# A change to a kernel

A Trainium2 kernel in Tile. Each change is traced through the code before it is run; then its result is given, and at the end why.

## The inputs

From the reference program:

~~~python
D_MODEL = 2048
BATCH = 1
SEQ = 512
DEPTH = 1
H_A = 8
DQK_A = 128
DV_A = 256
D_A = H_A * DV_A
QK_A = H_A * DQK_A
CHUNK = 64
CONV_K = 4
H_B = 16
D_NOPE = 128
D_ROPE = 64
D_HQK = D_NOPE + D_ROPE
D_VB = 128
D_B = H_B * D_VB
Q_LORA = 512
KV_LORA = 512
Q_BLOCK = 128
ROPE_THETA = 10000.0
EPS = 1e-6
NEG_INF = -1e30
SPLIT_SIZES = (QK_A, QK_A, D_A, D_A, H_A, H_A, D_A, Q_LORA, KV_LORA, D_ROPE, D_B, D_MODEL, D_MODEL)
N_IN = sum(SPLIT_SIZES)
kernel_name = "hybrid_mlstm_mla_gated_block"
_drawn_inputs = setup_inputs
def setup_inputs(seed: int = 0) -> dict:
    key = jax.random.key(seed)
    ks = jax.random.split(key, 16)
    f32 = jnp.float32
    def nrm(k, shape, scale):
        return jax.random.normal(k, shape, f32) * scale
    x = nrm(ks[0], (BATCH, SEQ, D_MODEL), 1.0)
    positions = (jax.random.randint(ks[1], (BATCH, 1), 0, 1024, dtype=jnp.int32)
                 + jnp.arange(SEQ, dtype=jnp.int32)[None, :])
    norm_g = 1.0 + nrm(ks[2], (DEPTH, D_MODEL), 0.02)
    w_in = nrm(ks[3], (DEPTH, D_MODEL, N_IN), D_MODEL ** -0.5)
    kb1, kb2 = jax.random.split(ks[4])
    gate_bias = jnp.concatenate([nrm(kb1, (DEPTH, H_A), 0.1),
                                 jnp.linspace(3.0, 6.0, H_A, dtype=f32)[None, :] + nrm(kb2, (DEPTH, H_A), 0.1)], axis=-1)
    conv_w = nrm(ks[5], (DEPTH, CONV_K, 2 * QK_A), CONV_K ** -0.5)
    mlstm_norm_g = 1.0 + nrm(ks[6], (DEPTH, D_A), 0.02)
    w_a = nrm(ks[7], (DEPTH, D_A, D_MODEL), D_A ** -0.5)
    q_lat_g = 1.0 + nrm(ks[8], (DEPTH, Q_LORA), 0.02)
    kv_lat_g = 1.0 + nrm(ks[9], (DEPTH, KV_LORA), 0.02)
    w_uq = nrm(ks[10], (DEPTH, Q_LORA, H_B * D_HQK), Q_LORA ** -0.5)
    w_ukv = nrm(ks[11], (DEPTH, KV_LORA, H_B * (D_NOPE + D_VB)), KV_LORA ** -0.5)
    q_norm_g = 1.0 + nrm(ks[12], (DEPTH, D_HQK), 0.02)
    k_norm_g = 1.0 + nrm(ks[13], (DEPTH, D_HQK), 0.02)
    w_b = nrm(ks[14], (DEPTH, D_B, D_MODEL), D_B ** -0.5)
    w_out = nrm(ks[15], (DEPTH, D_MODEL, D_MODEL), D_MODEL ** -0.5)
    return {"x": x, "positions": positions, "norm_g": norm_g, "w_in": w_in, "gate_bias": gate_bias,
            "conv_w": conv_w, "mlstm_norm_g": mlstm_norm_g, "w_a": w_a, "q_lat_g": q_lat_g,
            "kv_lat_g": kv_lat_g, "w_uq": w_uq, "w_ukv": w_ukv, "q_norm_g": q_norm_g,
            "k_norm_g": k_norm_g, "w_b": w_b, "w_out": w_out}
def setup_inputs(seed=0):
    import zlib
    import numpy as np
    out = dict(_drawn_inputs(seed))
    spreads = {}
    factors = {'norm_g': 7.557,
     'mlstm_norm_g': 8.0,
     'q_lat_g': 8.0,
     'kv_lat_g': 8.0,
     'q_norm_g': 8.0,
     'k_norm_g': 8.0}
    for name, (base, spread) in spreads.items():
        noise = np.random.default_rng([zlib.crc32(name.encode()), seed]).standard_normal(out[name].shape)
        drawn = base * np.exp(spread * noise) if base else spread * noise
        out[name] = __import__('jax').numpy.asarray(drawn.astype(out[name].dtype))
    for name, factor in factors.items():
        out[name] = (out[name] * factor).astype(out[name].dtype)
    return out
~~~

## The kernel

This version passes the check below. Parts that the changes do not touch are left out, as marked.

~~~python
# ... lines 1 to 6 stand in the diff
from concourse import mybir
from concourse._compat import with_exitstack
F32 = mybir.dt.float32
F32R = mybir.dt.float32r
BF16 = mybir.dt.bfloat16
I32 = mybir.dt.int32
AF = mybir.ActivationFunctionType
ALU = mybir.AluOpType
AX = mybir.AxisListType
P = 128
S = 512
T = S // P
D = 2048
KD = D // P
EPS = 1e-6
MASKED = -1e30
H_A, DK_A, DV_A = 8, 128, 256
H_B, DN, DR, DVB = 16, 128, 64, 128
DHQ = DN + DR
LORA = 512
KL = LORA // P
OFF_QA, OFF_KA, OFF_VA, OFF_OA, OFF_IF, OFF_ZA = 0, 1024, 2048, 4096, 6144, 6160
# ... lines 29 to 35 stand in the diff
    ctx: ExitStack,
    tc: tile.TileContext,
    x, positions, norm_g, w_in, gate_bias, conv_w, mlstm_norm_g, w_a,
    q_lat_g, kv_lat_g, w_uq, w_ukv, q_norm_g, k_norm_g, w_b, w_out,
    ident_c, tri_c, mask_c, freq_c,
    out,
):
    nc = tc.nc
    V, A, G, PE, SP = nc.vector, nc.scalar, nc.gpsimd, nc.tensor, nc.sync
    cst = ctx.enter_context(tc.tile_pool(name="cst", bufs=1))
    sp = ctx.enter_context(tc.tile_pool(name="sp", bufs=4))
    tp = ctx.enter_context(tc.tile_pool(name="tp", bufs=NB_T))
    pa = ctx.enter_context(tc.tile_pool(name="pa", bufs=NB_ACC, space=bass.MemoryType.PSUM))
    pb = ctx.enter_context(tc.tile_pool(name="pb", bufs=NB_AUX, space=bass.MemoryType.PSUM))
    dp = ctx.enter_context(tc.tile_pool(name="dp", bufs=1, space=bass.MemoryType.DRAM))
    cst.tile([P, 168], F32, tag="pad", name="pad")
    pools = {}
    def open_pool(name, side="left"):
        guard = tc.tile_pool(name=name, bufs=1, side=side, reuse_waits="tile")
        pools[name] = (guard, guard.__enter__())
        return pools[name][1]
    def close_pool(name):
        pools.pop(name)[0].__exit__(None, None, None)
    uid = [0]
    def nm(s):
        uid[0] += 1
        return f"{s}_{uid[0]}"
# ... lines 63 to 65 left out
    def big(shape, dt, name):
        p, n = big_pool[name in EARLY and len(big_pool) > 1]
        return p.tile(shape, dt, tag="big", name=nm(name), bufs=n)
    def tmp(n, name, dt=F32):
        return tp.tile([P, 516], dt, tag="tmp", name=nm(name))[:, :n]
    def small(shape, name, bufs=None):
        return sp.tile(shape, F32, tag=name, name=nm(name), bufs=bufs)
    def acc():
        return pa.tile([P, 512], F32, tag="acc", name=nm("acc"))
    def aux():
        return pb.tile([P, 512], F32, tag="aux", name=nm("aux"))
    def f32(ap):
        return ap.bitcast(F32)
    def split(dst_hi, dst_lo, src):
        hi = A.copy(dst_hi, src)
        lo = V.tensor_tensor(dst_lo, src, f32(dst_hi), ALU.subtract)
        return hi, lo
    def split_scaled(dst_hi, dst_lo, src, scale):
        A.activation(dst_hi, src, AF.Copy, scale=scale)
        V.scalar_tensor_tensor(dst_lo, src, scale, f32(dst_hi), ALU.mult, ALU.subtract)
    def mm3(ps, lh, ll, rh, rl, start, stop):
        PE.matmul(ps, lh, rh, start=start, stop=False)
        PE.matmul(ps, lh, rl, start=False, stop=False)
        PE.matmul(ps, ll, rh, start=False, stop=stop)
# ... lines 90 to 104 left out
    def behind_weights():
        return tc.issue_after(low[0].ins)
    def load_w(src, col, width, kn, first=0):
        per = max(1, 512 // width)
        hi = lo = None
        for i in range(kn):
            k = (i + first) % kn
            if k % per == 0:
                wp = wpool[0]
                raw = wp.tile([P, per, width], F32, tag="raw", name=nm("raw"), bufs=NB_RAW)
                loads[0] = SP.dma_start(
                    raw,
                    src[k * P:(k + per) * P, col:col + width].rearrange("(r p) c -> p r c", p=P),
                )
                hi = wp.tile([P, per, width], F32R, tag="whi", name=nm("whi"), bufs=NB_W)
                lo = wp.tile([P, per, width], F32R, tag="wlo", name=nm("wlo"), bufs=NB_L)
                with ExitStack() as held:
                    if hold[0]:
                        hold[0] -= 1
                        behind_parts(held)
                    low[0] = split(hi, lo, raw)[1]
            yield hi[:, k % per, :], lo[:, k % per, :]
    later = []
# ... lines 128 to 130 left out
    def proj_tok(weights, width, lhs, kn, evac):
        ps = [acc() for _ in range(T)]
        for k, (wh, wl) in enumerate(weights):
            lh, ll = lhs(k)
            for t in range(T):
                mm3(ps[t][:, :width], lh[:, t * P:(t + 1) * P], ll[:, t * P:(t + 1) * P], wh, wl,
                    k == 0, k == kn - 1)
            run_later()
            if k < kn - 1:
                yield T * 3 * width
        for t in range(T):
            evac(t, ps[t][:, :width])
        yield T * 3 * width
    def proj_ch(weights, nsub, rhs, kn, evac):
        ps = [acc() for _ in range(nsub)]
        for k, (wh, wl) in enumerate(weights):
            rh, rl = rhs(k)
            for s in range(nsub):
                mm3(ps[s], wh[:, s * P:(s + 1) * P], wl[:, s * P:(s + 1) * P], rh, rl,
                    k == 0, k == kn - 1)
            run_later()
            if k < kn - 1:
                yield nsub * 3 * S
        for s in range(nsub):
            evac(s, ps[s])
        yield nsub * 3 * S
    def drain(gen):
        for _ in gen:
            pass
    def weave(main, filler):
        for want in main:
            while want > 0:
                got = next(filler, None)
                if got is None:
                    break
                want -= got
    sap = open_pool("sap")
    h8p = open_pool("h8p", "right")
# ... lines 169 to 182 left out
    H8 = KD // 2
    hN, a11, sh, sl, whole = {}, [], [], [], {}
    def make_h(k):
        xr = x_in.pop(k)
        ps = aux()
        for t in range(T):
            PE.transpose(ps[:, t * P:(t + 1) * P], xr[:, t, :], ident)
        hi = hp.tile([P, S], F32R, tag=f"hh{k}", name=nm("hh"))
        lo = hp.tile([P, S], F32R, tag=f"hl{k}", name=nm("hl"))
# ... lines 192 to 213 left out
    def evac_c(g):
        def evac(t, ps):
            q, kv = cq_d[t // 2][:, t % 2, :], ckv_d[t // 2][:, t % 2, :]
            cc = tmp(368, "cc")
            copy = A.copy(cc, ps)
            if g == 2:
                copies.append(copy)
            if g == 0:
                A.dma_start(q[:, 0:368], cc)
            elif g == 1:
                A.dma_start(q[:, 368:512], cc[:, 0:144])
                A.dma_start(kv[:, 0:224], cc[:, 144:368])
            else:
                A.dma_start(kv[:, 224:512], cc[:, 0:288])
                V.tensor_copy(misc[:, t, :], ps[:, 288:368])
        return evac
    def load_c(col, gates):
        wp, n = wpool[0], 352 if gates else 368
        for k in range(KD):
            raw = wp.tile([P, 384], F32, tag="raw", name=nm("raw"), bufs=NB_RAW - 1)
            loads[0] = SP.dma_start(raw[:, :n], w_in[k * P:(k + 1) * P, col:col + n])
            hi = wp.tile([P, 384], F32R, tag="whi", name=nm("whi"), bufs=NB_W)
            lo = wp.tile([P, 384], F32R, tag="wlo", name=nm("wlo"), bufs=NB_L)
# ... lines 237 to 240 left out
    drain(proj_tok(load_c(OFF_C, False), 368, get_h, KD, evac_c(0)))
# ... lines 242 to 252 left out
        ps = aux()
# ... lines 254 to 259 left out
    def build(j):
# ... lines 261 to 264 left out
        def parts():
# ... lines 266 to 270 left out
            hi = h8p.tile([P, S], F32R, tag=f"h8h{j}", name=nm("h8h"))
            lo = h8p.tile([P, S], F32R, tag=f"h8l{j}", name=nm("h8l"))
# ... lines 273 to 283 left out
        def split_sums():
            for spill in spills:
                SP.dma_start(*spill)
            hi = sap.tile([P, 4, 256], F32R, tag=f"sh{j}", name=nm("sh"))
            lo = sap.tile([P, 4, 256], F32R, tag=f"sl{j}", name=nm("sl"))
# ... lines 289 to 308 left out
    cw = const([P, KD, 4], F32, "cw")
# ... lines 310 to 324 left out
    ] + [(cw[:, :, j], conv_w[0, j, :].rearrange("(k p) -> p k", p=P)) for j in range(4)]
    for _ in proj_tok(load_c(OFF_C + 368, False), 368, get_h, KD, evac_c(1)):
        with tc.issue_after(loads[0].ins):
            for _ in range(2):
                if small_loads:
                    SP.dma_start(*small_loads.pop(0))
    G.tensor_scalar(mgh, mgh, 0.5, None, ALU.mult)
    latT = [[], []]
    def latent(i, src, gain):
        c = [big([P, 2, 512], F32, "c") for _ in range(2)]
        for n in range(2):
            SP.dma_start(c[n], src[n])
        yield
        for k in range(KL):
            ps = aux()
            for t in range(T):
                PE.transpose(ps[:, t * P:(t + 1) * P], c[t // 2][:, t % 2, k * P:(k + 1) * P], ident)
            lt = big([P, 2, S], F32R, "lat")
            split_scaled(lt[:, 0, :], lt[:, 1, :], ps, gain[:, k:k + 1])
            latT[i].append((lt[:, 0, :], lt[:, 1, :]))
            yield 2000
    drain(proj_tok(load_c(OFF_C + 736, True), 368, get_h, KD, evac_c(2)))
    close_pool("wpc")
    close_pool("hp")
    v_d = [[dp.tile([P, T, 512], F32, tag=f"v{n}{i}", name=f"v{n}{i}") for n in "hl"] for i in range(4)]
    o_d, z_d, ga_g, gb_g = [
        [dp.tile([P, T, 512], F32, tag=f"{n}{i}", name=f"{n}{i}") for i in range(4)] for n in ("od", "zd", "gga", "ggb")]
    def tanh_out(dst):
        def done(t, src, inner):
            o = src if inner else tmp(512, "ot")
            A.activation(o, src, AF.Tanh, scale=0.5)
            A.dma_start(dst[:, t, :], o)
        return done
    def silu_out(dst):
        def done(t, src, inner):
            o = tmp(512, "ot")
            A.activation(o, src, AF.Tanh, scale=0.5)
# ... lines 362 to 367 stand in the diff
            split(hi, lo, src)
            A.dma_start(dst[0][:, t, :], f32(hi))
            A.dma_start(dst[1][:, t, :], f32(lo))
        return done
    def strassen(jobs, comb):
        count = [0]
        def load(src, row, col, ring):
            if ring:
                q = count[0] % NB_RING
                count[0] += 1
                raw = st["rra" if q < NB_RING - 1 else "rrb"].tile([P, 2, 512], F32, tag=f"rr{q}", name=nm("rr"))
            else:
                raw = st["rx"].tile([P, 2, 512], F32, tag="rx", name=nm("rx"), bufs=NB_X)
            SP.dma_start(raw, src[row:row + 256, col:col + 512].rearrange("(r p) c -> p r c", p=P))
            return raw
        half = H8 * P
        def prep(c, p, j):
            src, col = c["src"], c["col"]
            x, ring = c["x"], c["ring"]
            row = j * 256
            def minus(dst, a, b):
                V.tensor_tensor(dst, a, b, ALU.subtract)
            if p == 0:
                x[j] = load(src, row, col, False)
            elif p == 1:
                ring[0, j] = load(src, row, col + 512, True)
                minus(x[j], ring[0, j], x[j])
            elif p == 2:
                ring[1, j] = load(src, half + row, col + 512, True)
                minus(x[j], ring[1, j], x[j])
            elif p == 4:
                minus(ring[1, j], ring[1, j], ring[0, j])
            elif p == 5:
                ring[2, j] = load(src, half + row, col, True)
            elif p == 6:
                minus(x[j], x[j], ring[2, j])
        def part(c, p, j):
            w = c["ring"][1 if p in (3, 4) else 2, j] if p in (3, 4, 5) else c["x"][j]
            hi = st["wh"].tile([P, 2, 512], F32R, tag="sthi", name=nm("wh"), bufs=NB_HI)
            lo = st["wl"].tile([P, 2, 512], F32R, tag="stlo", name=nm("wl"), bufs=NB_LO)
            marks[:] = split(hi, lo, w)
            c["w"] = c.get("w", []) + [(hi, lo)]
        def mult(c, p, j):
            ps = c["ps"]
            if j == 0:
                if p == 0:
                    ps["a"] = [acc(), acc()]
                elif p == 1:
                    ps["c"] = [acc(), acc()]
                elif p in (2, 6):
                    ps["b"] = [aux(), aux()]
                elif p == 4:
                    ps["d"] = [acc(), aux()]
            out = ps["acbcdab"[p]]
            hi, lo = c["w"].pop(0)
# ... lines 423 to 429 stand in the diff
                    PE.matmul(out[i], lh[:, tok], hi[:, n, :], start=first, stop=False, skip_group_check=cont)
                    PE.matmul(out[i], lh[:, tok], lo[:, n, :], start=False, stop=False, skip_group_check=cont)
                    PE.matmul(out[i], ll[:, tok], hi[:, n, :], start=False, stop=k == H8 - 1, skip_group_check=cont)
        def finish(c, p):
            ps, outs = c["ps"], c["outs"]
            def keep(name, src):
                c[name] = st["s15"].tile([P, 2, 512], F32, tag=name, name=nm(name))
                later.extend(lambda i=i: A.copy(c[name][:, i, :], src[i]) for i in range(2))
            def summed(i, t, n, a, b, op):
                o = tmp(512, "co")
                V.tensor_tensor(o, a, b, op)
                outs[n](t, o, True)
            if p == 0:
                keep("s1", ps["a"])
            elif p == 1:
                keep("s5", ps["c"])
            elif p in (2, 4):
                u, src = c["s1"], ps["b" if p == 2 else "d"]
                later.extend(lambda i=i: V.tensor_tensor(u[:, i, :], src[i], u[:, i, :], ALU.add) for i in range(2))
                if p == 4:
                    later.extend(lambda i=i: summed(i, 2 + i, 1, c["s5"][:, i, :], u[:, i, :], ALU.add) for i in range(2))
            elif p == 3:
                later.extend(lambda i=i: summed(i, i, 1, ps["c"][i], c["s1"][:, i, :], ALU.add) for i in range(2))
            elif p == 5:
                later.extend(lambda i=i: outs[0](i, ps["a"][i], False) for i in range(2))
# ... lines 455 to 462 stand in the diff
        part(*steps[0])
        for i in copies:
            tc.add_manual_dep(i.ins, marks[0].ins.name, in_turn, reason="first weights before the copies")
        for n, s in enumerate(steps):
            if n + 2 < len(steps):
                prep(*steps[n + 2])
            if n + 1 < len(steps):
                part(*steps[n + 1])
            mult(*s)
            run_later()
            if s[2] == H8 // 2 - 1:
                finish(s[0], s[1])
            yield 12 * 512
    def comb_h(p, k):
        while len(a11 if p == 0 else sh) <= k:
            run_later()
        if p == 0:
            return a11[k][:, 0, :], a11[k][:, 1, :]
        if p in (5, 6):
            n = slice((p - 5) * 256, (p - 4) * 256)
            return tuple(x[:, n] for x in hN[H8 + k])
        n = {1: 0, 2: 1, 3: 3, 4: 2}[p]
        return sh[k][:, n, :], sl[k][:, n, :]
# ... lines 486 to 495 stand in the diff
    ssr = const([P, T], F32, "ssr")
    krope = const([P, T, DR], F32, "krope")
    def rope_setup():
        V.tensor_copy(pos_f, pos_i)
        jq, z2, sn, cs = [rB[:, a * P:(a + 1) * P] for a in range(4)]
        angf, cosf = [wg_raw.rearrange("p k c -> p (k c)")[:, a * P:(a + 1) * P] for a in range(2)]
# ... lines 502 to 510 left out
        rest = math.pi / 2
        parts = []
        for _ in range(4):
            m, e = math.frexp(rest)
            part = math.floor(m * 64) / 64 * 2.0 ** e
            parts.append(part)
            rest -= part
        parts.append(rest)
        for part in parts:
            V.scalar_tensor_tensor(angf, jq, -part, angf, ALU.mult, ALU.add)
# ... lines 521 to 532 left out
        V.tensor_scalar(cs, z2, CC[0], None, ALU.mult)
# ... lines 534 to 592 left out
    def normalised(src):
# ... lines 594 to 609 left out
        for _ in range(4):
            yield
        for t in range(T):
# ... lines 613 to 617 left out
            SP.dma_start(src[t // 2][:, t % 2, :], x)
    side = chain(rope_setup(), normalised(cq_d), normalised(ckv_d))
    lats = [latent(i, src, gain) for i, (src, gain) in enumerate(((cq_d, qlg), (ckv_d, kvlg)))]
    last = 28 * len(jobs) - 9
    for n, _ in enumerate(strassen(jobs, comb_h)):
        if n == last:
            close_pool("sap")
            wpool[0] = open_pool("wp")
            big_pool.extend((None, (open_pool("bpa"), NB_A)))
            for lat in lats:
                next(lat)
        elif n >= 28:
            with ExitStack() as held:
                behind_parts(held)
                next(side, None)
    assert next(side, None) is None
    hold[0] = 3
    while later:
        run_later()
    for n in reversed(STP):
        close_pool(n)
    big_pool[0] = (open_pool("bpb"), NB_B)
    htp = open_pool("htp", "right")
    for k in range(H8):
        ht = htp.tile([P, 2, S], F32R, tag=f"ht{k}", name=nm("ht"))
        SP.dma_start(f32(ht), htop_d[k])
        hN[k] = (ht[:, 0, :], ht[:, 1, :])
    def load_h(col):
        return load_w(w_in, col, 256, KD, first=H8)
    def get_n(k):
        return hN[(k + H8) % KD]
# ... lines 649 to 654 stand in the diff
        def evac_q(t, ps):
            pv = ps.rearrange("p (u f) -> p u f", u=2)
            A.copy(qn[:, t], pv[:, :, 0:DN])
            V.tensor_copy(qr[:, t], pv[:, :, DN:DHQ])
            for u in range(2):
                A.activation(junk[:, :DHQ], pv[:, u, :], AF.Square, accum_out=ss[:, 0, t, u:u + 1])
        yield from proj_tok(load_w(w_uq, p * 384, 384, KL), 384, lambda k: latT[0][k], KL, evac_q)
        kn = big([P, T, 2, DN], F32, "kn")
        vh = big([P, T, 2, DVB], F32R, "vh")
        vl = big([P, T, 2, DVB], F32R, "vl")
        def evac_kv(t, ps):
            pv = ps.rearrange("p (u w f) -> p u w f", u=2, w=2)
            V.tensor_copy(kn[:, t], pv[:, :, 0, :])
            split(vh[:, t], vl[:, t], pv[:, :, 1, :])
            for u in range(2):
                A.activation(junk[:, :DN], pv[:, u, 0, :], AF.Square, accum_out=ss[:, 1, t, u:u + 1])
        yield from proj_tok(load_w(w_ukv, p * 512, 512, KL), 512, lambda k: latT[1][k], KL, evac_kv)
        ms = small([P, 2, T, 2], "ms")
        V.tensor_tensor(ss[:, 1], ss[:, 1], ssr.unsqueeze(2).broadcast_to([P, T, 2]), ALU.add)
        V.tensor_scalar(ms, ss, 1.0 / DHQ, EPS, ALU.mult, ALU.add)
        rs = small([P, 2, T, 2], "rs")
        rsqrt(rs.rearrange("p a t u -> p (a t u)"), ms.rearrange("p a t u -> p (a t u)"), 16)
        srq = small([P, T, 2], "srq")
        G.tensor_scalar(srq, rs[:, 0], DHQ ** -0.5, None, ALU.mult)
        qro = tmp(512, "qro").rearrange("p (t u f) -> p t u f", t=T, u=2)
        qrt = tmp(512, "qrt").rearrange("p (t u f) -> p t u f", t=T, u=2)
        def ub(tab):
            return tab.unsqueeze(2).broadcast_to([P, T, 2, tab.shape[-1]])
        G.tensor_tensor(qro, qr, ub(rqa), ALU.mult)
        G.tensor_tensor(qrt[:, :, :, 0:32], qr[:, :, :, 32:64], ub(rqb[:, :, 0:32]), ALU.mult)
        G.tensor_tensor(qrt[:, :, :, 32:64], qr[:, :, :, 0:32], ub(rqb[:, :, 32:64]), ALU.mult)
        G.tensor_tensor(qro, qro, qrt, ALU.add)
        krs = tmp(512, "krs").rearrange("p (t u f) -> p t u f", t=T, u=2)
# ... lines 688 to 700 stand in the diff
        ps = {}
        for name in ("qro", "krs"):
            ps[name] = aux()
            for t in range(T):
                PE.transpose(ps[name][:, t * P:(t + 1) * P], c[name][:, t].rearrange("p u f -> p (u f)"), ident)
        q = c["qst"] = big([P, 2, S], F32R, "qst")
        hi = c["krh"] = big([P, 2, S], F32R, "krh")
        lo = c["krl"] = big([P, 2, S], F32R, "krl")
        for u in range(2):
            own, other = halves(u)
            G.memset(f32(lo[other, u, :]), 0.0)
            split(q[own, u, :], q[other, u, :], ps["qro"][own])
            split(hi[own, u, :], lo[own, u, :], ps["krs"][own])
            G.tensor_copy(hi[other, u, :], f32(hi[own, u, :]))
    def transposed(src, scale, name):
        ps = aux()
        for t in range(T):
            PE.transpose(ps[:, t * P:(t + 1) * P], src(t), ident)
        o = big([P, 2, S], F32R, name)
        if scale is None:
            split(o[:, 0, :], o[:, 1, :], ps)
        else:
            split_scaled(o[:, 0, :], o[:, 1, :], ps, scale)
        return o
    def scores(c, u, i):
        h = c[u]
        n = max(256, (i + 1) * P)
        ib = slice(i * P, (i + 1) * P)
        qnT, knT, qst, krh, krl = h["qnT"], h["knT"], c["qst"], c["krh"], c["krl"]
        ps = aux()
        mm3(ps[:, :n], qnT[:, 0, ib], qnT[:, 1, ib], knT[:, 0, :n], knT[:, 1, :n], True, False)
        PE.matmul(ps[:, :n], qst[:, u, ib], krh[:, u, :n], start=False, stop=False)
        PE.matmul(ps[:, :n], qst[:, u, ib], krl[:, u, :n], start=False, stop=True)
# ... lines 734 to 744 left out
    def probs_t(c, u, i):
# ... lines 746 to 753 left out
        ps = aux()
        for j in range(i + 1):
            PE.transpose(ps[:, j * P:(j + 1) * P], pr[:, j * P:(j + 1) * P], ident)
        pv = ps.rearrange("p (j i) -> p j i", i=P)
        na = min(2, i + 1)
        split(pt_a[0][:, 0:na, ib], pt_a[1][:, 0:na, ib], pv[:, 0:na, :])
        if i >= 2:
            nb = i - 1
            ob = slice(i * P - 256, i * P - 256 + P)
            split(pt_b[:, 0, 0:nb, ob], pt_b[:, 1, 0:nb, ob], pv[:, 2:2 + nb, :])
    def values(p, c, u):
# ... lines 765 to 774 left out
        go = tmp(512, "go")
        V.tensor_tensor(go, po, c["gz"][:, u, :], ALU.mult)
        SP.dma_start(gb_d[p][:, u, :], go)
    def pair_attn(p, c):
        for u in range(2):
            c[u] = dict(
                qnT=transposed(lambda t: c["qn"][:, t, u, :], gqn[:, 0:1], "qnT"),
                knT=transposed(lambda t: c["kn"][:, t, u, :], gkn[:, 0:1], "knT"),
            )
            if u == 0:
                rope_operands(c)
        yield KEYS_AHEAD
        for step in ("S00 S01", "X00 S02", "X01 S03", "X02 S10", "X03 S11", "O0 X10 S12", "X11 S13", "X12", "X13", "O1"):
            for w in step.split():
                u = int(w[1])
                if w[0] == "S":
                    scores(c, u, int(w[2]))
# ... lines 792 to 798 stand in the diff
    G.memset(f32(nT), 0.0)
    pick = const([P, 8], F32R, "pick")
    G.memset(f32(pick), 0.0)
    G.tensor_copy(pick[0:8, :], ident[0:8, 0:8])
    G.tensor_copy(pick[32:40, :], ident[32:40, 32:40])
    emm = const([P, T, 8], F32, "emm")
    ab = const([P, T, T, 8], F32, "ab")
    def mlstm_gates():
        gt = small([P, T, 16], "gt", bufs=1)
# ... lines 808 to 810 left out
        e = small([P, T, 8], "lg_e", bufs=1)
        V.scalar_tensor_tensor(e, fp, -1.0, fp, ALU.mult, ALU.max)
        A.activation(e, e, AF.Exp, scale=-1.0)
        zq = small([P, T, 8], "lg_z", bufs=1)
# ... lines 815 to 817 left out
        wq = small([P, T, 8], "lg_w", bufs=1)
# ... lines 819 to 827 left out
        lfT = tmp(512, "lfT")[:8, :]
        iT = tmp(512, "iT")[:8, :]
        mT = tmp(512, "mT")[:8, :]
        ps = aux()
        ps2 = aux()
        for t in range(T):
            PE.transpose(ps[:8, t * P:(t + 1) * P], lf[:, t, :], ident)
            PE.transpose(ps2[:8, t * P:(t + 1) * P], gt[:, t, 0:8], ident)
# ... lines 836 to 839 left out
        ps = aux()
        for t in range(T):
            PE.matmul(ps[:8, t * P:(t + 1) * P], lf[:, t, :], tri, start=True, stop=True)
        V.tensor_tensor(iT, mT, ps[:8, :], ALU.subtract)
        split(nT[0:8, :], nT[32:40, :], iT)
        yield 4000
        ps = aux()
        lff = lf.rearrange("p t h -> p (t h)")
        PE.matmul(ps[:, 0:32], tri, lff, start=True, stop=True)
        PE.matmul(ps[:, 32:64], ones, lff, start=True, stop=True)
        for t in range(T):
            PE.transpose(ps[:, 64 + 8 * t:72 + 8 * t], mT[:, t * P:(t + 1) * P], ident[:8, :8])
        gs = const([P, T, 8], F32, "gs")
        V.tensor_copy(gs.rearrange("p t h -> p (t h)"), ps[:, 32:64])
        A.activation(emm.rearrange("p t h -> p (t h)"), ps[:, 64:96], AF.Exp, scale=-1.0)
        for j in range(T):
# ... lines 856 to 907 stand in the diff
        G.memset(f32(vh[:, :, 256:257]), 1.0)
        G.memset(f32(vh[:, :, 257:258]), 0.0)
        SP.dma_start(f32(vh[:, :, 0:256]), v_d[h // 2][0][:, :, cols])
        yield
        vl = c["vl"] = big([P, T, 288], F32R, "vl")
        G.memset(f32(vl[:, :, 256:258]), 0.0)
        SP.dma_start(f32(vl[:, :, 0:256]), v_d[h // 2][1][:, :, cols])
        yield
        to = big([P, T, 256], F32, "to")
        SP.dma_start(to, o_d[h // 2][:, :, cols])
        yield
        og = c["og"] = big([P, T, 256], F32, "og")
        SP.dma_start(og, z_d[h // 2][:, :, cols])
        yield
        yield
        yield
        with behind_weights():
            V.scalar_tensor_tensor(og, to, 1.0, og, ALU.add, ALU.mult)
    def head_mlstm(h, c):
        qT, kT, vh, vl = (c[n] for n in ("qT", "kT", "vh", "vl"))
        pn = aux()
        PE.matmul(pn, pick[:, h:h + 1].broadcast_to([P, P]), nT, start=True, stop=True)
        wd_a = big([P, 2, S], F32, "wda")
        wd_b = big([P, 2, 256], F32, "wdb")
        pt_a = [big([P, 2, S], F32R, "sta") for _ in range(2)]
        pt_b = big([P, 2, 2, 256], F32R, "stb")
        def dst(j):
# ... lines 935 to 938 left out
        for j in range(T):
            wd, sh, sl = dst(j)
            n = S - j * P
            V.tensor_scalar(wd[:, 0:P], pn[:, j * P:(j + 1) * P], ab[:, j, j, h:h + 1], None, ALU.max)
            for i in range(j, T):
                o = (i - j) * P
                A.activation(wd[:, o:o + P], wd[:, 0:P] if i == j else pn[:, i * P:(i + 1) * P], AF.Exp,
# ... lines 946 to 952 left out
            split(sh, sl, wd)
            yield MLSTM_STEP
        num = big([P, T, 288], F32, "num")
        ss = small([P, T], "ssn")
        for i in range(T):
            ps = aux()
            for j in range(i + 1):
                _, sh, sl = dst(j)
                o = slice((i - j) * P, (i - j + 1) * P)
                mm3(ps[:, :258], sh[:, o], sl[:, o], vh[:, j, 0:258], vl[:, j, 0:258], j == 0, j == i)
            A.copy(num[:, i, 0:258], ps[:, :258])
            A.activation(junk[:, :256], ps[:, :256], AF.Square, accum_out=ss[:, i:i + 1])
            yield MLSTM_STEP
# ... lines 966 to 977 left out
    def head_scale(h, c):
        num, rs, og = (c[n] for n in ("num", "rs", "og"))
        with behind_weights():
            for t in range(T):
                V.scalar_tensor_tensor(og[:, t, :], num[:, t, 0:256], rs[:, t:t + 1], og[:, t, :], ALU.mult, ALU.mult)
    def head_out(h, c):
        for s in range(2):
            ps = aux()
            for t in range(T):
                PE.transpose(ps[:, t * P:(t + 1) * P], c["og"][:, t, s * P:(s + 1) * P], ident)
            go = tmp(512, "go")
# ... lines 989 to 1076 stand in the diff
    def transpose_y(k):
        ps = aux()
        for t in range(T):
            PE.transpose(ps[:, t * P:(t + 1) * P], u_t[k // 4][:, t, (k % 4) * P:(k % 4 + 1) * P], ident)
        y = gp.tile([P, 2, S], F32R, tag="g", name=nm("y"), bufs=16)
        split(y[:, 0, :], y[:, 1, :], ps)
        yT[k] = (y[:, 0, :], y[:, 1, :])
    for d in range(4):
        th = g2p.tile([P, T, 512], F32, tag="gate", name=nm("gate"), bufs=1)
        SP.dma_start(th, ga_g[d])
        def evac_a(t, ps, th=th, u=u_t[d]):
            V.scalar_tensor_tensor(th[:, t, :], th[:, t, :], 1.0, ps, ALU.add, ALU.mult)
            V.tensor_tensor(u[:, t, :], u[:, t, :], th[:, t, :], ALU.add)
        drain(proj_tok(load_w(w_a, d * 512, 512, KD), 512, get_ga, KD, evac_a))
        later.extend(lambda k=k: transpose_y(k) for k in range(4 * d, 4 * d + 4))
    def get_y(k):
        while k not in yT:
            run_later()
        return yT[k]
    for c0, width in ((0, 512), (512, 512), (1024, 512), (1536, 256), (1792, 256)):
        nb = slice(c0, c0 + width)
        def evac_out(t, ps, nb=nb):
            xo = tmp(nb.stop - nb.start, "xo")
            SP.dma_start(xo, x[0, t * P:(t + 1) * P, nb])
            V.scalar_tensor_tensor(xo, ps, 0.25, xo, ALU.mult, ALU.add)
            SP.dma_start(out[0, t * P:(t + 1) * P, nb], xo)
        drain(proj_tok(load_w(w_out, c0, width, KD), width, get_y, KD, evac_out))
    for name in ("g2p", "wp", "up", "gp"):
        close_pool(name)
_INS = ["x", "positions", "norm_g", "w_in", "gate_bias", "conv_w", "mlstm_norm_g", "w_a",
        "q_lat_g", "kv_lat_g", "w_uq", "w_ukv", "q_norm_g", "k_norm_g", "w_b", "w_out"]
_STACKED = {"w_in", "w_a", "w_uq", "w_ukv", "w_b", "w_out"}
# ... lines 1109 to 1118 left out
def kernel(**inputs):
# ... lines 1120 to 1129 left out
    for name, a in arrays.items():
        args.append(nc.dram_tensor(name, a.shape, mybir.dt.from_np(a.dtype), kind="ExternalInput").ap())
    args.append(nc.dram_tensor("out_0", (1, S, D), F32, kind="ExternalOutput").ap())
# ... lines 1133 to 1136 left out
~~~

## The check

Each version is built for the chip and then run in the instruction-level simulator with its race detector on. The run must end, and the outputs must be finite and agree with the reference within bounds. A version can fail by a data race, a semaphore race, a deadlock, NaN or inf, wrong values, a read of memory that it has not written, or a refusal by the build. The simulator fills memory that was never written with NaN and refuses most reads of bytes that still belong to an earlier tile. Tile gives a tile its slot at its first write; tiles of one tag take their slots in the order in which the code first writes them, while other ready work may be reordered; a deadlock over slots is found when the kernel is built. The race detector takes semaphore waits and drains, with what follows from them, as order. Queue order serves between TensorE's matmuls and transposes, except in the row-tile case below; on another engine it does not order a compute instruction's write after an earlier compute instruction's read, whatever the distance. It also counts as data races, when nothing orders them, two engines on one PSUM bank and 32-partition quadrant, reads included; two matmuls from different row tiles of one tiling mode into one bank and quadrant; and two Pool instructions in which different Q7 cores both read or both write the same 16 partitions, the cores being counted from each operand's start partition. A wait on an engine's compute instruction covers its earlier compute instructions. Most reads of SBUF or PSUM bytes last written under another tensor's name are refused, padding included.

## Change 1, to the kernel above

~~~diff
--- before.py
+++ after.py
@@ -1,6 +1,6 @@
 import math
 from contextlib import ExitStack
-from itertools import chain
+from itertools import chain, islice
 import numpy as np
 import concourse.bass as bass
 import concourse.tile as tile
@@ -29,7 +29,7 @@
 OFF_C, OFF_ZB, OFF_GA, OFF_GB = 8208, 9296, 11344, 13392
 NB_RAW, NB_W, NB_L, NB_A, NB_B, NB_HEAD, NB_T, NB_ACC, NB_AUX = 4, 3, 2, 15, 12, 17, 6, 5, 3
 NB_X, NB_RING, NB_HI, NB_LO = 5, 8, 3, 2
-KEYS_AHEAD, ATTN_STEP, MLSTM_STEP, OUT_AHEAD, G_AHEAD, CONV_WAIT = 8000, 7800, 6000, 10000, 6, 8
+KEYS_AHEAD, ATTN_STEP, MLSTM_STEP, OUT_AHEAD, G_AHEAD = 8000, 7800, 4500, 8000, 6
 EARLY = {"lat", "c", "gz", "vh", "vl", "rope", "rk"}
 @with_exitstack
 def hybrid_kernel(
@@ -362,6 +362,14 @@
             V.scalar_tensor_tensor(o, o, 1.0, src, ALU.add, ALU.mult)
             A.dma_start(dst[:, t, :], o)
         return done
+    def silu_out_ch(dst):
+        def done(t, src, inner):
+            o = tmp(512, "ot")
+            A.activation(o, src, AF.Tanh, scale=0.5)
+            V.scalar_tensor_tensor(o, o, 1.0, src, ALU.add, ALU.mult)
+            n = (t // 2) * 256
+            A.dma_start(dst[t % 2][:, :, n:n + 256], o.rearrange("p (s c) -> p s c", s=2))
+        return done
     def split_out(dst):
         def done(t, src, inner):
             hi, lo = tmp(512, "oh", F32R), tmp(512, "ol", F32R)
@@ -423,7 +431,13 @@
             for n in range(2):
                 k = 2 * j + n
                 lh, ll = comb(p, k)
-                for i in range(2):
+                for i in range(4 if c["ch"] else 0):
+                    o, ch = out[i // 2][:, (i % 2) * 256:(i % 2 + 1) * 256], slice(i * P, (i + 1) * P)
+                    first = k == 0 and p not in (3, 5) and i % 2 == 0
+                    PE.matmul(o, hi[:, n, ch], lh, start=first, stop=False, skip_group_check=True)
+                    PE.matmul(o, hi[:, n, ch], ll, start=False, stop=False, skip_group_check=True)
+                    PE.matmul(o, lo[:, n, ch], lh, start=False, stop=k == H8 - 1, skip_group_check=True)
+                for i in range(0 if c["ch"] else 2):
                     tok = slice(i * P, (i + 1) * P)
                     first = k == 0 and p not in (3, 5)
                     cont = p in (3, 5)
@@ -455,8 +469,8 @@
             else:
                 later.extend(lambda i=i: summed(i, 2 + i, 0, c["s1"][:, i, :], ps["b"][i], ALU.subtract) for i in range(2))
         steps = []
-        for src, col, outs in jobs:
-            c = dict(src=src, col=col, outs=outs, x={}, ring={}, ps={})
+        for src, col, outs, ch in jobs:
+            c = dict(src=src, col=col, outs=outs, ch=ch, x={}, ring={}, ps={})
             steps += [(c, p, j) for p in range(7) for j in range(H8 // 2)]
         prep(*steps[0])
         prep(*steps[1])
@@ -486,10 +500,12 @@
     STP = ("rra", "rx", "wl", "wh", "rrb", "s15")
     st = {n: open_pool(n, "right") for n in STP}
     jobs = []
+    gz_d = [dp.tile([P, 2, S], F32, tag=f"gz{p}", name=f"gz{p}") for p in range(8)]
+    gz_pairs = [gz_d[2 * i:2 * i + 2] for i in range(4)]
     for off, dst, kind in ((OFF_OA, o_d, tanh_out), (OFF_ZA, z_d, silu_out), (OFF_GA, ga_g, tanh_out),
-                           (OFF_GB, gb_g, tanh_out), (OFF_VA, v_d, split_out)):
+                           (OFF_GB, gb_g, tanh_out), (OFF_ZB, gz_pairs, silu_out_ch), (OFF_VA, v_d, split_out)):
         for i in range(2):
-            jobs.append((w_in, off + 1024 * i, [kind(dst[2 * i]), kind(dst[2 * i + 1])]))
+            jobs.append((w_in, off + 1024 * i, [kind(dst[2 * i]), kind(dst[2 * i + 1])], off == OFF_ZB))
     pos_f = const([P, T], F32, "pos_f")
     rq = const([P, 2, T, DR], F32, "rq")
     rqa, rqb = rq[:, 0], rq[:, 1]
@@ -649,6 +665,8 @@
     gb_d = [dp.tile([P, 2, S], F32, tag=f"gb{p}", name=f"gb{p}") for p in range(8)]
     ga_d = [dp.tile([P, 2, S], F32, tag=f"ga{p}", name=f"ga{p}") for p in range(8)]
     def pair_proj(p, c):
+        c["gz"] = big([P, 2, S], F32, "gz")
+        SP.dma_start(c["gz"], gz_d[p])
         qn = big([P, T, 2, DN], F32, "qn")
         qr = tmp(512, "qr").rearrange("p (t u f) -> p t u f", t=T, u=2)
         ss = small([P, 2, T, 2], "ss")
@@ -688,13 +706,14 @@
         G.tensor_tensor(krs, ub(krope), rs[:, 1].unsqueeze(3).broadcast_to([P, T, 2, DR]), ALU.mult)
         G.tensor_tensor(kn, kn, rs[:, 1].unsqueeze(3).broadcast_to([P, T, 2, DN]), ALU.mult)
         c.update(qn=qn, kn=kn, vh=vh, vl=vl, qro=qro, krs=krs, srq=srq)
-    def pair_gate(p, c):
-        gz = c["gz"] = big([P, 2, S], F32, "gz")
+    qk_d = [dp.tile([P, 2, S], F32, tag=f"qk{h}", name=f"qk{h}") for h in range(H_A)]
+    def block_qk(n):
+        p, odd = divmod(n, 2)
         def evac(s, ps):
-            th = tmp(512, "th")
-            A.activation(th, ps, AF.Tanh, scale=0.5)
-            V.scalar_tensor_tensor(gz[:, s, :], th, 1.0, ps, ALU.add, ALU.mult)
-        yield from proj_ch(load_h(OFF_ZB + p * 256), 2, get_n, KD, evac)
+            x = tmp(512, "xq")
+            A.copy(x, ps)
+            A.dma_start(qk_d[2 * p + s][:, odd, :], x)
+        yield from proj_ch(load_h((OFF_KA if odd else OFF_QA) + p * 256), 2, get_n, KD, evac)
     def halves(u):
         return slice(u * 64, u * 64 + 64), slice(64 - u * 64, 128 - u * 64)
     def rope_operands(c):
@@ -792,7 +811,6 @@
                 elif w[0] == "X":
                     probs_t(c, u, int(w[2]))
                 else:
-                    drain(gates[p] or ())
                     values(p, c, u)
             yield ATTN_STEP
     nT = const([P, S], F32R, "nT")
@@ -856,52 +874,97 @@
             V.tensor_tensor(ab[:, j, j, :], ip[:, j, :], ps[:, 8 * j:8 * j + 8], ALU.subtract)
             for i in range(j + 1, T):
                 V.tensor_tensor(ab[:, j, i, :], ab[:, j, i - 1, :], gs[:, i - 1, :], ALU.add)
+    def reload(src, pool, dst):
+        g = []
+        def fetch():
+            p, n = divmod(len(g), 2)
+            g.append(pool.tile([P, 2, S], F32R, tag="g", name=nm("g"), bufs=16))
+            SP.dma_start(f32(g[-1][:, 1, :]), src[p][:, n, :])
+        for _ in range(G_AHEAD):
+            fetch()
+        yield
+        for k in range(KD):
+            if len(g) < KD:
+                fetch()
+            split(g[k][:, 0, :], g[k][:, 1, :], f32(g[k][:, 1, :]))
+            dst.append((g[k][:, 0, :], g[k][:, 1, :]))
+            yield
+    def lazily(g, rest):
+        def get(k):
+            while k + 1 >= len(g) and len(g) < KD:
+                next(rest)
+            return g[k]
+        return get
+    u_t = []
+    def out_b(d):
+        def evac(t, ps):
+            u = u_t[d]
+            V.scalar_tensor_tensor(u[:, t, :], u[:, t, :], 1.0, ps, ALU.add, ALU.mult)
+        for k, want in enumerate(proj_tok(load_w(w_b, d * 512, 512, KD), 512, get_gb, KD, evac)):
+            if k == H8:
+                u_t.append(pools["up"][1].tile([P, T, 512], F32, tag=f"u{d}", name=f"u{d}"))
+                SP.dma_start(u_t[d], gb_g[d])
+            yield want
     cs = [dict() for _ in range(8)]
-    first = pair_gate(0, cs[0])
-    weave(chain(*lats), first)
-    drain(first)
+    blocks = [block_qk(n) for n in range(8)]
+    weave(chain(*lats), blocks[0])
+    drain(blocks[0])
     drain(pair_proj(0, cs[0]))
-    second = pair_gate(1, cs[1])
-    weave(mlstm_gates(), second)
-    drain(second)
-    gates = [None, None] + [pair_gate(p, cs[p]) for p in range(2, 8)]
-    for p in range(8):
-        proj = pair_proj(p + 1, cs[p + 1]) if p < 7 else iter(())
-        weave(pair_attn(p, cs[p]), chain(gates[p] or (), proj, *gates[max(2, p + 1):p + 3]))
+    weave(mlstm_gates(), blocks[1])
+    drain(blocks[1])
+    ahead = chain(*blocks[2:])
+    for p in range(7):
+        proj = pair_proj(p + 1, cs[p + 1])
+        weave(pair_attn(p, cs[p]), chain(proj, ahead))
         drain(proj)
         cs[p] = None
+    drain(ahead)
+    close_pool("htp")
+    close_pool("h8p")
+    gp = open_pool("gp", "right")
+    gB = []
+    rest = reload(gb_d, gp, gB)
+    next(rest)
+    get_gb = lazily(gB, rest)
+    filler = chain(*(out_b(d) for d in range(4)))
+    weave(pair_attn(7, cs[7]), islice(filler, 7))
     close_pool("bpb")
     close_pool("bpa")
     big_pool[:] = [(open_pool("bph"), NB_HEAD)]
-    def conv_qk(p, base, blk, res, wait):
-        def evac(s, ps):
-            k = blk + 2 * p + s
+    open_pool("up", "right")
+    def head_conv(h, c):
+        xs, parts = [], []
+        for n in range(2):
             xp = tmp(516, "xp")
             G.memset(xp[:, 0:3], 0.0)
-            A.copy(xp[:, 3:515], ps)
+            SP.dma_start(xp[:, 3:515], qk_d[h][:, n, :])
+            xs.append(xp)
+        def conv(n):
+            xp, k = xs[n], 8 * n + h
             o = big([P, 2, S], F32R, "qkT")
-            b = []
+            c["kT" if n else "qT"] = o
+            b = tmp(512, "cv")
             def taps(j0, j1):
                 for j in range(j0, j1):
-                    V.scalar_tensor_tensor(b[0], xp[:, j:j + S], cw[:, k, j:j + 1], b[0], ALU.mult, ALU.add)
-            def first():
-                b.extend((tmp(512, "cv"), tmp(512, "th")))
-                with behind_weights():
-                    V.tensor_scalar(b[0], xp[:, 3:515], cw[:, k, 3:4], None, ALU.mult)
-                    taps(0, 1)
-            def second():
-                taps(1, 3)
-                A.activation(b[1], b[0], AF.Tanh, scale=0.5)
-            def third():
-                V.scalar_tensor_tensor(b[0], b[1], 1.0, b[0], ALU.add, ALU.mult)
-                A.copy(o[:, 0, :], b[0])
-            def fourth():
-                V.tensor_tensor(o[:, 1, :], b[0], f32(o[:, 0, :]), ALU.subtract)
-            if s == 0:
-                later.extend([lambda: None] * wait)
-            later.extend((first, second, third, fourth))
-            res.append(o)
-        yield from proj_ch(load_h(base + p * 256), 2, get_n, KD, evac)
+                    V.scalar_tensor_tensor(b, xp[:, j:j + S], cw[:, k, j:j + 1], b, ALU.mult, ALU.add)
+            with behind_weights():
+                V.tensor_scalar(b, xp[:, 3:515], cw[:, k, 3:4], None, ALU.mult)
+                taps(0, 1)
+            yield
+            taps(1, 3)
+            th = xp[:, 0:512]
+            A.activation(th, b, AF.Tanh, scale=0.5)
+            yield
+            V.scalar_tensor_tensor(b, th, 1.0, b, ALU.add, ALU.mult)
+            A.copy(o[:, 0, :], b)
+            yield
+            V.tensor_tensor(o[:, 1, :], b, f32(o[:, 0, :]), ALU.subtract)
+            yield
+        q, k = conv(0), conv(1)
+        for turn in ((), (), (), (q,), (q, k), (q, k), (q, k), (k,)):
+            for part in turn:
+                next(part)
+            yield
     def head_load(h, c):
         cols = slice((h % 2) * 256, (h % 2 + 1) * 256)
         vh = c["vh"] = big([P, T, 288], F32R, "vh")
@@ -989,88 +1052,37 @@
             A.activation(go, ps, AF.Copy, scale=mgh[:, 2 * h + s:2 * h + s + 1])
             SP.dma_start(ga_d[h][:, s, :], go)
         hs[h] = None
-    def block_qk(n, wait=CONV_WAIT):
-        p, res = n // 2, []
-        yield from conv_qk(p, *((OFF_KA, 8) if n % 2 else (OFF_QA, 0)), res, wait)
-        for u in range(2):
-            hs[2 * p + u]["kT" if n % 2 else "qT"] = res[u]
     hs = [dict() for _ in range(H_A)]
-    for n in range(3):
-        drain(block_qk(n, 0))
-    drain(head_load(0, hs[0]))
-    def reload(src, pool, dst):
-        g = []
-        def fetch():
-            p, n = divmod(len(g), 2)
-            g.append(pool.tile([P, 2, S], F32R, tag="g", name=nm("g"), bufs=16))
-            SP.dma_start(f32(g[-1][:, 1, :]), src[p][:, n, :])
-        for _ in range(G_AHEAD):
-            fetch()
-        yield
-        for k in range(KD):
-            if len(g) < KD:
-                fetch()
-            split(g[k][:, 0, :], g[k][:, 1, :], f32(g[k][:, 1, :]))
-            dst.append((g[k][:, 0, :], g[k][:, 1, :]))
-            yield
-    def lazily(g, rest):
-        def get(k):
-            while k + 1 >= len(g) and len(g) < KD:
-                next(rest)
-            return g[k]
-        return get
-    u_t = []
-    def out_b(d):
-        u = up.tile([P, T, 512], F32, tag=f"u{d}", name=f"u{d}")
-        SP.dma_start(u, gb_g[d])
-        u_t.append(u)
-        def evac(t, ps):
-            V.scalar_tensor_tensor(u[:, t, :], u[:, t, :], 1.0, ps, ALU.add, ALU.mult)
-        yield from proj_tok(load_w(w_b, d * 512, 512, KD), 512, get_gb, KD, evac)
     def heads():
         for h in range(H_A):
-            ahead = head_load(h + 1, hs[h + 1]) if h + 1 < H_A else iter(())
+            conv = ahead = iter(())
+            if h + 1 < H_A:
+                conv, ahead = head_conv(h + 1, hs[h + 1]), head_load(h + 1, hs[h + 1])
             for n, want in enumerate(head_mlstm(h, hs[h])):
+                next(conv, None)
                 next(ahead, None)
                 if h and n == 4:
                     head_scale(h - 1, hs[h - 1])
                 if h and n == 6:
                     head_out(h - 1, hs[h - 1])
                 yield want
+            drain(conv)
             drain(ahead)
-            yield None
         for _ in range(2):
             yield OUT_AHEAD
         head_scale(H_A - 1, hs[H_A - 1])
         for _ in range(2):
             yield OUT_AHEAD
         head_out(H_A - 1, hs[H_A - 1])
-    filler = block_qk(3)
-    done = 0
-    for want in heads():
-        if want is not None:
-            weave([want], filler)
-            continue
-        done += 1
-        if done < 5:
-            drain(filler)
-            filler = block_qk(done + 3, CONV_WAIT if done < 4 else 0)
-        elif done == 5:
-            drain(filler)
-            close_pool("htp")
-            close_pool("h8p")
-            gp = open_pool("gp", "right")
-            up = open_pool("up", "right")
-            gB = []
-            rest = reload(gb_d, gp, gB)
-            next(rest)
-            get_gb = lazily(gB, rest)
-            filler = chain(out_b(0), out_b(1))
-    drain(filler)
+    start = head_conv(0, hs[0])
+    for load in head_load(0, hs[0]):
+        next(start)
+        next(filler)
+    drain(start)
+    weave(heads(), filler)
     close_pool("bph")
     g2p = open_pool("g2p")
-    for d in range(2, 4):
-        drain(out_b(d))
+    drain(filler)
     gA = []
     get_ga = lazily(gA, reload(ga_d, g2p, gA))
     yT = {}
~~~

### Trace

1. The diff, hunk by hunk.
 - The import gains `islice`. `CONV_WAIT` goes, `MLSTM_STEP` becomes 4500 and `OUT_AHEAD` 8000.
 - `silu_out_ch` is new: it writes `[P,2,256]` pieces to DRAM tiles.
 - `mult` gains a channel-major loop over PSUM half-banks, with weights stationary.
 - Jobs carry a fourth field. `gz_d` is 8 DRAM tiles, and two ZB jobs precede the VA pair.
 - `pair_proj` loads `gz` by DMA. `pair_gate` is replaced by `block_qk`, which writes `qk_d`.
 - `values` no longer drains a gate.
 - `reload`, `lazily` and `out_b` move earlier, and the pair loop is rewoven with one shared `ahead`.
 - `conv_qk` becomes `head_conv`, which reads `qk_d`. `heads` and its filler are rewritten.

2. Channel-major matmuls. For i=0..3 the target is `out[i // 2][:, (i % 2) * 256:...]`. This is [128 channels, 256 tokens], two groups to a 2 KiB bank. Does the second group lose its start? At k=0, i=0 has `first` true, and the whole bank's bits clear. Group i=1 runs with start=False on clear bits, so its first matmul overwrites and the later ones add. The Trainium skill's PSUM page allows exactly this for disjoint columns in one bank: first_mm only on the first matmul issued there. For p=3 and p=5 no start is given, so "c" and "a" keep accumulating. The operands are 128 stationary columns and 256 moving columns, and the sum hi·lh + hi·ll + lo·lh keeps all three products. The half-bank closes at `first = k == 0 and p not in (3, 5) and i % 2 == 0`.

3. Layout of `gz_d`. Job i, half n gives `gz_pairs[2*i+n]`, and `t % 2` selects the bank, that is the 256-channel pair. The rearranged (s c) puts group s in `dst[..][:, s, ...]`, and `t // 2` selects the token half. The old gate wrote channel p*256 + s*128 to `gz[:, s, :]`, which is the same map. Are all four t values written for each n? p=5 gives t=0,1 and p=6 gives t=2,3 for n=0. p=3 and p=4 do so for n=1. Every byte is written before `SP.dma_start(c["gz"], gz_d[p])`, under its own name, and Tile orders the DRAM tile.

4. Strassen length. There are now 12 jobs of 28 steps, and `last = 28*12-9 = 327`. That is step 19 of the final job (p=4, j=3), after which p=5 and 6 read only `hN`. Closing `sap` there holds as before, and `side` gets more turns than before.

5. Slots of `bpa` (15). `lat` holds 8, and each pair holds gz, vh and vl. Two pairs make 14, so the load of the next gz has a place, and pair p-1 frees its three after its own values.

6. The pair loop and the `acc` slots. `acc` has `NB_ACC` = 5 slots, one bank each. `proj_tok` takes `[acc() for _ in range(T)]`, four. `block_qk` through `proj_ch` takes two, live from k=0 to the evacuation after k=15. Can a block be open when a projection starts? The loop weaves `chain(proj, ahead)`, with `ahead` shared across pairs and not drained between them, so the counts decide.

7. Running `weave` for p=0. `pair_attn` yields 8000 once and then 7800 for each of 10 strings, 11 turns. `want` is local to a turn, so overshoot is not carried.
 - The query projection yields 4*3*384 = 4608 four times, two per turn: turns 1 and 2.
 - The kv projection yields 6144 four times, two per turn: turns 3 and 4.
 - Turn 5 finishes the tail of `pair_proj(1)`, which has no yield, and enters `ahead`.
 - `block_qk` yields 2*3*512 = 3072, three per turn (6144 < 7800 < 9216). Turns 5 to 11 give 21 yields.
 - A block has 16, so blocks[2] ends and blocks[3] stops after 5.
 `drain(proj)` does nothing more, and blocks[3] is left open with two acc tiles holding partial sums for 5 of 16 k.

8. Trip p=1. `pair_proj(2)` is traced first. Its query projection wants four acc tiles while 5 - 2 = 3 are free, so t=0,1,2 take slots and t=3 of k=0 must wait. Only the two tiles of blocks[3] can be released, and only by `A.copy(x, ps)` in its evac, after matmuls i=5..15.

9. Could the scheduler bring those matmuls forward? i=5 uses the second half of a weight tile already loaded (`per` = 2), so it may run. i=6 needs a new `whi`/`wlo` pair. In code order those tiles follow the weights of `pair_proj(2)`: four for `w_uq` (width 384, per = 1), then four for `w_ukv`. Tiles of one tag are first written in code order. `wlo` has `NB_L` = 2 slots: query k=0 and k=1 fill them. Query k=2 needs k=0 released, which needs the matmul of t=3, which needs an acc slot. So the `wlo` tile for i=6 is never written, blocks[3] never evacuates, and t=3 never gets its bank. The cycle is closed, and no order of ready work opens it.

10. Did the previous loop meet this? Its chain held `gates[max(2, p + 1):p + 3]`. At p=0 that is only gates[2], with 16 of the 21 available yields, so it ended complete. At p=1 gates[2] was spent and gates[3] ran its 16. No gate stayed open across a projection. The list's limit was the guard, and `chain(proj, ahead)` drops it.

11. The remaining places, briefly. `islice(filler, 7)` stops `out_b(0)` after k=6, and `u0` is made at k == 8, after `open_pool("up", "right")`. `head_load` gives 6 further yields, so k runs through 12 there and the pool exists. `gp` needs 16*4 KiB = 64 KiB, the amount released by `htp` (8*4 KiB) and `h8p` (16*2 KiB). In `head_conv`, `th = xp[:, 0:512]` overwrites the taps' source only after `taps(1, 3)`, and Tile tracks that reuse.

12. Weighing. The channel-major product, the `gz_d` map and the later pools close. The open block under `chain(proj, ahead)` is certain: 2 + 4 acc tiles against 5, with the block's release behind weight tiles ordered after the stalled projection's own. It should be met when the kernel is built, before any simulated value matters, as a deadlock over slots.

Verdict before the run: it deadlocks (chance of passing: 5 in 100).

### Result

The version deadlocked.

~~~text
DeadlockException: Deadlock detected!
Tile acc_1805_10605 (needed by I-10621, InstMatmult from kernel.py::87) is waiting for a slot of tag 'acc' of pool 'pa' (bufs=5); all of that tag's slots are held by acc_1772_10474, acc_1773_10475, acc_1802_10602, acc_1803_10603, acc_1804_10604.
Tile whi_1824_10692 (needed by I-10694, InstTensorCopy from kernel.py::80) is waiting for a slot of tag 'whi' of pool 'wp' (bufs=3); all of that tag's slots are held by whi_1807_10608, whi_1810_10626, whi_1821_10674.
Tile wlo_1822_10675 (needed by I-10677, InstTensorTensor from kernel.py::81) is waiting for a slot of tag 'wlo' of pool 'wp' (bufs=2); all of that tag's slots are held by wlo_1808_10609, wlo_1811_10627.
Tile raw_1852_10810 (needed by I-10811, InstDMACopy from kernel.py::115) is waiting for a slot of tag 'raw' of pool 'wp' (bufs=4); all of that tag's slots are held by raw_1820_10672, raw_1823_10690, raw_1841_10754, raw_1844_10772.
Tile aux_1848_10795 (needed by I-10796, InstMatmult from kernel.py::87) is waiting for a slot of tag 'aux' of pool 'pb' (bufs=3); all of that tag's slots are held by aux_1829_10728, aux_1830_10732, aux_1847_10790.
If the tiles on a line above must be live at the same time, raise bufs= for their tag or give some of them another tag.
  line 1145, in kernel: with tile.TileContext(nc) as tc:
~~~

## Trying a fix

Steps 6 to 9 found it. `acc_1772` and `acc_1773` are the open block's, `acc_1802` to `acc_1804` the projection's, and `acc_1805` is refused; `wlo_1822` waits behind `wlo_1808` and `wlo_1811`. Each trip must close its block before the next projection begins, by a bounded chain drained at its end.

~~~diff
--- before.py
+++ after.py
@@ -913,11 +913,9 @@
     weave(mlstm_gates(), blocks[1])
     drain(blocks[1])
-    ahead = chain(*blocks[2:])
     for p in range(7):
-        proj = pair_proj(p + 1, cs[p + 1])
-        weave(pair_attn(p, cs[p]), chain(proj, ahead))
-        drain(proj)
+        ahead = chain(pair_proj(p + 1, cs[p + 1]), *blocks[p + 2:p + 3])
+        weave(pair_attn(p, cs[p]), ahead)
+        drain(ahead)
         cs[p] = None
-    drain(ahead)
     close_pool("htp")
     close_pool("h8p")
~~~

Trips 0 to 5 each take one of `blocks[2]` to `blocks[7]` and finish it, so a projection starts with no block's `acc` tile unreleased: at most four of five are its own. The 21 yields cover a block's 16. The remaining risk is what the deadlock hid: `out_b(0)` holds four `acc` tiles through `pair_attn(7)`, and the rewoven heads share six `tmp` and 17 `bph` slots. These counts appear to fit. Chance of passing: 80 in 100.

The patched version passed the check.

The run confirms that closing the block within its trip cures the deadlock, and that the later slots hold; the patched version was not run on a chip. The patch gives up the shared chain: the 5 spare yields of trips 0 to 4 no longer begin the next block. Trip 5 takes the last block, and trip 6 has no block. "Each trip must close its block" is too strong: finishing it at the head of the next trip would serve.

## Why change 1 failed

The deciding rule, that tiles of one tag are first written in code order, is the check's: a block's remaining weight tiles cannot pass those of a projection traced before them. Before the change, the slice `gates[max(2, p + 1):p + 3]` offered each trip at most one unspent gate of 16 yields, and that gate ended within the trip, so no gate held `acc` slots when the next projection asked for four.

On a chip. The build stops while the instructions are being ordered, so no program exists and nothing reaches a chip.

The trace in hindsight. Steps 7 to 9 decided it, and their counts recount: 11 turns, 21 block yields, 16 plus 5, and 2 held slots against 4 wanted of 5. The drain that step 1 places in `values` stood in `pair_attn`, just before `values(p, c, u)`, and no count rests on it. Step 5's total of 14 assumes that no other name from `EARLY` holds a slot there, since lines are left out; step 11's space sum also stands beside left-out lines. The patched version keeps the half-bank groups, the `gz_d` map and the pool order, so its run settles these doubts for the simulator. The trace named no second fault, and none showed.

To carry over. When a generator that holds slots across yields is shared between loop trips, count the yields each trip consumes. If it can pause midway, add its held slots to what the next trip requests, and check whether its release needs tiles whose tag gives them their slots only after tiles of that request.
